# A change to a kernel

A Trainium2 kernel in raw Bass. Each change is traced through the code before it is run; then its result is given, and at the end why.

## The inputs

From the reference program:

~~~python
D_MODEL = 1024
BATCH = 1
SEQ = 1024
DEPTH = 1
DEC_BATCH = 1
DEC_SEQ = 512
PAST_LEN = 128
HEAD_DIM = 64
DA_HEADS = 4
DA_QK = DA_HEADS * 2 * HEAD_DIM
DA_V = DA_HEADS * 2 * HEAD_DIM
WA_Q_HEADS = 8
WA_KV_HEADS = 2
WA_REP = WA_Q_HEADS // WA_KV_HEADS
WA_Q = WA_Q_HEADS * HEAD_DIM
WA_KV = WA_KV_HEADS * HEAD_DIM
WINDOW = 128
BLOCK = 128
C_DA_Q = 0
C_DA_K = C_DA_Q + DA_QK
C_DA_V = C_DA_K + DA_QK
C_WA_Q = C_DA_V + DA_V
C_WA_K = C_WA_Q + WA_Q
C_WA_V = C_WA_K + WA_KV
IN_COLS = C_WA_V + WA_KV
MIX_WIDTH = DA_V + WA_Q
N_BUCKETS = 32
MAX_DISTANCE = 128
N_BIAS_HEADS = DA_HEADS + WA_Q_HEADS
N_EXPERTS = 16
EXPERT_FF = 1024
CAPACITY_FACTOR = 2
RMS_EPS = 1e-6
SUBLN_EPS = 1e-5
kernel_name = "hybrid_diffattn_swa_ec_encoder"
_drawn_inputs = setup_inputs
def setup_inputs(seed: int = 0) -> dict:
    key = jax.random.key(seed)
    ks = jax.random.split(key, 20)
    f32 = jnp.float32
    nrm = lambda k, shape, s: jax.random.normal(k, shape, f32) * s
    return {
        "x_prompt": nrm(ks[0], (BATCH, SEQ, D_MODEL), 1.0),
        "x_sample": nrm(ks[1], (DEC_BATCH, DEC_SEQ, D_MODEL), 1.0),
        "rel_bias": nrm(ks[2], (N_BUCKETS, N_BIAS_HEADS), 0.1),
        "norm1": 1.0 + nrm(ks[3], (DEPTH, D_MODEL), 0.01),
        "w_in": nrm(ks[4], (DEPTH, D_MODEL, IN_COLS), D_MODEL ** -0.5),
        "lam_q1": nrm(ks[5], (DEPTH, HEAD_DIM), 0.1),
        "lam_k1": nrm(ks[6], (DEPTH, HEAD_DIM), 0.1),
        "lam_q2": nrm(ks[7], (DEPTH, HEAD_DIM), 0.1),
        "lam_k2": nrm(ks[8], (DEPTH, HEAD_DIM), 0.1),
        "subln_g": 1.0 + nrm(ks[9], (DEPTH, 2 * HEAD_DIM), 0.01),
        "sink": nrm(ks[10], (DEPTH, WA_Q_HEADS), 0.5),
        "w_o": nrm(ks[11], (DEPTH, MIX_WIDTH, D_MODEL), MIX_WIDTH ** -0.5),
        "norm2": 1.0 + nrm(ks[12], (DEPTH, D_MODEL), 0.01),
        "w_router": nrm(ks[13], (DEPTH, D_MODEL, N_EXPERTS), D_MODEL ** -0.5),
        "w_gate": nrm(ks[14], (DEPTH, N_EXPERTS, D_MODEL, EXPERT_FF), D_MODEL ** -0.5),
        "w_up": nrm(ks[15], (DEPTH, N_EXPERTS, D_MODEL, EXPERT_FF), D_MODEL ** -0.5),
        "w_down": nrm(ks[16], (DEPTH, N_EXPERTS, EXPERT_FF, D_MODEL), EXPERT_FF ** -0.5),
        "final_norm": 1.0 + nrm(ks[17], (D_MODEL,), 0.01),
    }
def setup_inputs(seed=0):
    import zlib
    import numpy as np
    out = dict(_drawn_inputs(seed))
    spreads = {}
    factors = {'norm1': 4.081,
     'lam_q1': 27.413,
     'subln_g': 6.257,
     'sink': 8.0,
     'norm2': 5.886,
     'final_norm': 32.939}
    for name, (base, spread) in spreads.items():
        noise = np.random.default_rng([zlib.crc32(name.encode()), seed]).standard_normal(out[name].shape)
        drawn = base * np.exp(spread * noise) if base else spread * noise
        out[name] = __import__('jax').numpy.asarray(drawn.astype(out[name].dtype))
    for name, factor in factors.items():
        out[name] = (out[name] * factor).astype(out[name].dtype)
    return out
~~~

## The kernel

This version passes the check below. Parts that the changes do not touch are left out, as marked.

~~~python
from contextlib import ExitStack
import math
import numpy as np
import concourse.bass as bass
from concourse import mybir
F32 = mybir.dt.float32
F32R = mybir.dt.float32r
U32 = mybir.dt.uint32
ALU = mybir.AluOpType
ACT = mybir.ActivationFunctionType
AX = mybir.AxisListType
P = 128
D = 1024
KT = D // P
N_PROMPT, N_SAMPLE = 1024, 512
N = N_PROMPT + N_SAMPLE
TILES = N // P
CHUNK = 512
CHUNKS = N // CHUNK
TPC = CHUNK // P
HD = 64
DA_HEADS = 4
WA_PAIRS = 4
IN_COLS = 2304
C_DA_V, C_WA_Q, C_WA_K = 1024, 1536, 2048
SLAB = 256
WINDOW = 128
BUCKETS, MAX_DIST, BIAS_HEADS = 32, 128, 12
DA_ROW = 2 * N_PROMPT
WA_ROW = 4 * P
BIAS_COLS = DA_ROW + WA_ROW
MASKED = -1.0e30
EXPERTS, FF = 16, 1024
CAP_P, CAP_S = 2 * N_PROMPT // EXPERTS, 2 * N_SAMPLE // EXPERTS
SLOTS = CAP_P + CAP_S
HALF_ROW, SAMPLE_ROW = 32, 64
LIST_ROWS = SAMPLE_ROW + EXPERTS
# ... lines 38 to 41 left out
ROUNDS, PROMPT_ROUNDS = TILES // 2, N_PROMPT // P // 2
RMS_EPS, SUBLN_EPS = 1e-6, 1e-5
LAMBDA_INIT = 0.8 - 0.6 * math.exp(-0.3 * 0)
# ... lines 45 to 52 left out
        return stack.enter_context(self.nc.semaphore(name))
def bank(p, b, cols=512, start=0):
    return p.psum[:, b * 512 + start:b * 512 + start + cols]
def transposed_tile(p, b):
    return p.psum[:, b * 512:b * 512 + 1024].rearrange("p (k n) -> p k n", k=KT)
def projections(p):
    nc, d = p.nc, p.dram
# ... lines 60 to 73 stand in the diff
        x_lo = p.sb("x_lo", [P, KT, CHUNK], R, stack=st)
        w_parts = p.sb("w_parts", [P, 2, 2, KT, SLAB], R, stack=st)
        w_hi, w_lo = w_parts[:, :, 0], w_parts[:, :, 1]
        small = p.sb("small", [P, 16], stack=st)
        room = p.mixed[:, :, :].rearrange("p k n -> p (k n)")
        def take(start, *shape):
            dims = dict(zip("abc", shape))
            words = int(np.prod(shape))
            names = " ".join(dims)
            return room[:, start:start + words].rearrange(f"p ({names}) -> p {names}", **dims), start + words
        slab, at = take(0, 2, KT, SLAB)
        q_stage, at = take(at, 2, CHUNK)
# ... lines 86 to 97 stand in the diff
        later_consts = sem("later_consts")
        masked_set = sem("masked_set")
        norm1_loaded = sem("norm1_loaded")
        x_loaded = [sem(f"x_loaded{k}") for k in range(TPC)]
        slab_loaded = [sem(f"slab_loaded{i}") for i in range(2)]
        ident_zeroed = sem("ident_zeroed")
        ident_ready = sem("ident_ready")
# ... lines 105 to 107 left out
        norm1_scaled = sem("norm1_scaled")
        xn_ready = sem("xn_ready")
        x_transposed = sem("x_transposed")
        x_rounded = sem("x_rounded")
        x_split = sem("x_split")
        w_hi_done = sem("w_hi_done")
        w_split = sem("w_split")
        projected = sem("projected")
# ... lines 116 to 118 left out
        bias_made = sem("bias_made")
        bias_kept = sem("bias_kept")
        bias_rows_stored = sem("bias_rows_stored")
        bias_spread = sem("bias_spread")
        lam_step = sem("lam_step")
        lam_exp = sem("lam_exp")
        def ge(eng, s, value):
# ... lines 126 to 139 stand in the diff
                    for t in range(TPC)]
        def used(c, s):
            return GROUPS * c + CREDIT + (groups(s)[-1][0] + 1 if s >= 0 else groups(NS + s)[-1][0] + 1 - GROUPS)
        def w_columns(s):
            return SLAB if s < 8 else P
        with nc.Block() as block:
            @block.sync
            def _(sp):
                def load_x(c, k):
                    t = TPC * c + k
                    ge(sp, x_transposed, 2 * (t - TPC + 1))
                    sp.dma_start(xin[:, k, :], x_v[bass.ds(t, 1)].rearrange("a p n -> (a p) n")
                                 ).then_inc(x_loaded[k], 16)
                def load_slab(c, s):
                    sp.wait_ge(w_split, NS * c + s + 1)
                    kind, col = SLABS[s]
                    if kind == "wq":
                        for g in range(2):
                            for j in range(2):
                                at = j * P + g * HD
                                sp.dma_start(slab[:, s % 2, :, at:at + HD],
                                             w_v[:, :, col + g * 256 + j * HD:col + g * 256 + (j + 1) * HD]
                                             ).then_inc(slab_loaded[s % 2], 16)
                    else:
                        n = w_columns(s)
                        for quarter in range(4):
                            ks = slice(2 * quarter, 2 * quarter + 2)
# ... lines 167 to 177 stand in the diff
                sp.dma_start(p.sink[:, :], d["sink"].partition_broadcast(P)).then_inc(lam_loaded, 16)
                sp.dma_start(p.norm2[:, :], d["norm2"].rearrange("(k p) -> p k", p=P),
# ... lines 180 to 187 stand in the diff
                sp.wait_ge(bias_spread, 16 * BIAS_HEADS)
                sp.wait_ge(later_consts, 16)
            @block.gpsimd
            def _(pool):
                pool.memset(p.minus_half[:, :], -0.5).then_inc(ident_zeroed, 1)
                pool.memset(p.d_eps[:, :], D * RMS_EPS).then_inc(ident_zeroed, 1)
                pool.memset(p.ident[:, :], 0.0).then_inc(ident_zeroed, 1)
                pool.memset(p.o_eps[:, :], P * SUBLN_EPS).then_inc(ident_zeroed, 1)
                pool.wait_ge(ident_zeroed, 4)
                pool.affine_select(out=p.ident[:, :], in_=p.ident[:, :], compare_op=ALU.not_equal, fill=1.0,
                                   base=0, pattern=[[-1, P]], channel_multiplier=1).then_inc(ident_ready, 1)
                def rstd(c, k):
                    t = TPC * c + k
                    pool.wait_ge(squared, t + 1)
                    ge(pool, xn_ready, t - TPC + 1)
                    pool.tensor_tensor(small[:, k:k + 1], small[:, k:k + 1], p.d_eps[:, :], ALU.add
                                       ).then_inc(eps_added, 1)
                    pool.wait_ge(eps_added, t + 1)
                    pool.tensor_tensor(small[:, TPC + k:TPC + k + 1], small[:, k:k + 1], p.minus_half[:, :],
# ... lines 207 to 229 stand in the diff
                            dst = q_v[row, bass.ds(TPC * c, TPC), :, m * P:(m + 1) * P].rearrange("b d q -> d b q")
                            pool.dma_start(dst, q_stage[HD * m:HD * (m + 1), j, :].rearrange("p (b q) -> p b q", q=P)
                                           ).then_inc(q_stored[j], 16)
                over_chunks(pool, body)
                for j in range(2):
                    pool.wait_ge(q_stored[j], 32 * Q_ROWS // 2 * CHUNKS)
            @block.vector
            def _(dve):
                dve.sem_inc(x_split, 4)
                dve.sem_inc(w_split, 2)
                dve.memset(rel[BUCKETS:BUCKETS + 1, :], MASKED).then_inc(masked_set, 1)
                def norm(c, k):
                    dve.wait_ge(rstd_ready, TPC * c + k + 1)
                    dve.scalar_tensor_tensor(xin[:, k, :], xin[:, k, :], small[:, TPC + k:TPC + k + 1], norm1,
                                             ALU.mult, ALU.mult).then_inc(xn_ready, 1)
                def split_xT(c, k):
                    for half in range(2):
                        dve.wait_ge(x_rounded, 2 * (TPC * c + k) + half + 1)
# ... lines 248 to 270 stand in the diff
                    dve.wait_ge(projected, used(c, s - 2))
# ... lines 272 to 290 stand in the diff
                                    own, other = slice(HD * m, HD * (m + 1)), slice(HD * (1 - m), HD * (2 - m))
                                    dst = p.kS[:, 2 * h + m, bass.ds(c * CHUNK, CHUNK)]
                                    last = dve.tensor_tensor(dst[other, :], bank(p, 4 + b)[own, :],
                                                             dst[own, :].bitcast(F32), ALU.subtract)
                                last.then_inc(bank_free[b], 1)
                        if kind == "wk":
                            g, b, use, j = groups(s)[0]
                            for m in range(2):
                                kept += 1
                                dve.wait_ge(part_kept, PARTS * c + kept)
                                own, other = slice(HD * m, HD * (m + 1)), slice(HD * (1 - m), HD * (2 - m))
                                dst = p.wkS[:, m, bass.ds(c * CHUNK, CHUNK)]
                                last = dve.tensor_tensor(dst[other, :], bank(p, 4 + b)[own, :],
                                                         dst[own, :].bitcast(F32), ALU.subtract)
                            last.then_inc(bank_free[b], 1)
                        if kind == "wv":
                            for g, b, use, t in groups(s):
                                kept += 1
                                dve.wait_ge(part_kept, PARTS * c + kept)
# ... lines 310 to 315 stand in the diff
                for i in range(2):
                    act.sem_inc(bank_free[i], 1)
                def square(c, k):
                    t = TPC * c + k
                    act.wait_ge(x_loaded[k], 16 * (c + 1))
                    ge(act, squared, t)
# ... lines 322 to 364 stand in the diff
                                               ).then_inc(bank_free[b], 1)
# ... lines 366 to 393 stand in the diff
                        for i, (lhsT, rhs) in enumerate(passes):
# ... lines 395 to 412 stand in the diff
                        i = s % 2
                        for g, b, use, j in groups(s):
                            cols, toks = slice(j * P, (j + 1) * P), slice(j * P, (j + 1) * P)
                            if kind in ("q", "wq", "k", "wk"):
                                product(b, use, g, c, bank(p, 4 + b), [
                                    (lambda kt: w_hi[:, i, kt, cols], lambda kt: x_hi[:, kt, :]),
# ... lines 419 to 433 stand in the diff
        self.r, self.k = r, k
        self.n = ROUND * r + k
        self.blk = 2 * r + k // 8
        self.differential = k % 2 == 0
        self.row = k % 8 // 2
        self.slot = self.row % 2
        self.stat = k % 8
        self.nth = (ROUND // 2) * r + k // 2
        self.nth_in_slot = 2 * self.blk + self.row // 2
# ... lines 443 to 455 left out
def window_keys(blk):
    right_edge = isinstance(blk, int) and blk in (N_PROMPT // P - 1, TILES - 1)
    first = 0 if at_left_edge(blk) else 1
    return (blk - first) * P, (2 if first == 0 or right_edge else 3) * P
def attention(p):
    nc, d = p.nc, p.dram
    with ExitStack() as st:
# ... lines 463 to 473 left out
        def col(it, name, width=1, at=0):
            c = {"max": 0, "negmax": 2, "sum": 4, "recip": 6, "coef": 8, "sumsq": 9, "rstd": 10}[name] + at
# ... lines 476 to 505 left out
        def ge(eng, s, value):
            if not isinstance(value, int) or value > 0:
                eng.wait_ge(s, value)
        def rounds(eng, step):
# ... lines 510 to 522 left out
        with nc.Block() as block:
            @block.sync
            def _(sp):
# ... lines 526 to 529 left out
                def step(it):
                    ge(sp, q_split, it.n - 1)
                    sp.sem_inc(sp_waits_taken, 1)
                    row = it.row if it.differential else 4 + it.row
                    src = d["q"][row, bass.ds(it.blk, 1)].rearrange("a d n -> (a d) n")
# ... lines 535 to 552 left out
            def _(pool):
                def split_q(it):
                    i = it.k % 2
                    pool.wait_ge(q_rounded, it.n + 1)
                    pool.tensor_tensor(q_parts[:, i, :, 1, :], q_raw[:, i], q_parts[:, i, :, 0, :].bitcast(F32),
                                       ALU.subtract).then_inc(q_split, 1)
                def step(it):
# ... lines 560 to 566 left out
                    pool.tensor_tensor(col(o, "sumsq"), col(o, "sumsq"), p.o_eps[:, :], ALU.add).then_inc(o_eps, 1)
# ... lines 568 to 574 left out
            def _(dve):
                sinks = p.sink[:, :].rearrange("p (m j a) -> p j m a", m=2, a=1)
                negsink = p.negsink[:, :].rearrange("p (m j) -> p j m", m=2)
                def add_bias_and_max(it):
# ... lines 579 to 582 left out
                    else:
# ... lines 584 to 586 left out
                        dve.tensor_copy(logits_wa[:, it.slot, :, 0:1], sinks[:, it.row]).then_inc(sinks_placed, 1)
# ... lines 588 to 602 left out
                    else:
                        dve.scalar_tensor_tensor(col(it, "negmax", 2), col(it, "max", 2), -1.0, negsink[:, it.row, :],
                                                 ALU.mult, ALU.min).then_inc(negmax_ready, 1)
# ... lines 606 to 619 left out
                def combine(it):
# ... lines 621 to 626 left out
                    dve.tensor_scalar(col(it, "coef"), col(it, "sum"), col(it, "recip", 1, 1), p.neglam[:, :],
                                      ALU.mult, ALU.mult).then_inc(coef_ready, 1)
                    dve.wait_ge(coef_ready, it.nth + 1)
                    dve.scalar_tensor_tensor(logits_da[:, it.slot, 0, 0:width], logits_da[:, it.slot, 1, 0:width],
                                             col(it, "coef"), logits_da[:, it.slot, 0, 0:width],
                                             ALU.mult, ALU.add).then_inc(combined, 1)
# ... lines 633 to 644 left out
            def _(act):
                def round_q(it):
# ... lines 647 to 649 left out
                    act.activation(q_parts[:, i, :, 0, :], q_raw[:, i], ACT.Copy).then_inc(q_rounded, 1)
                def evacuate_pT(it):
# ... lines 652 to 654 left out
                    for g in range(2):
                        act.wait_ge(transposed, 2 * it.n + g + 1)
                        dst = pT_da if it.differential else pT_wa
# ... lines 658 to 660 left out
                def square(it):
                    act.wait_ge(pv_done, it.n + 1)
                    act.wait_ge(recip_ready, it.n + 1)
                    ge(act, o_squared, it.nth)
                    act.activation(o_squares[:, :], out_bank(it), ACT.Square, scale=col(it, "recip"),
                                   accum_out=col(it, "sumsq")).then_inc(o_squared, 1)
# ... lines 667 to 676 left out
                def mix(it):
                    act.wait_ge(o_transposed, it.n + 1)
                    row = it.row if it.differential else 4 + it.row
                    act.activation(p.mixed[:, row, bass.ds(it.blk * P, P)], turned_bank(it), ACT.Copy,
                                   scale=p.subg[:, :] if it.differential else 1.0).then_inc(mixed, 1)
# ... lines 682 to 692 left out
            def _(pe):
                def transpose_probs(it):
# ... lines 695 to 702 left out
                    for g in range(2):
                        for b in range(blocks):
                            if it.differential:
                                c = (g * blocks + b) * P
                                src = logits_da[:, it.slot, 0, c:c + P]
                            else:
                                src = logits_wa[:, it.slot, g, 1 + b * P:1 + (b + 1) * P]
                            mm = pe.transpose(bank(p, 4 + g, P, b * P), src, p.ident[:, :])
                        mm.then_inc(transposed, 1)
                def scores(it):
# ... lines 713 to 717 left out
                    for c in range(0, width, 512):
                        w = min(512, width - c)
                        for m in range(2):
                            for part in range(2):
                                k_src = p.kS[:, 2 * it.row + m, k0 + c:k0 + c + w] if it.differential \
                                    else p.wkS[:, m, bass.ds(k0, w)]
                                mm = pe.matmul(bank(p, 2 * m + c // 512, w), q_parts[:, it.k % 2, m, part, :], k_src,
                                               start=(part == 0), stop=(part == 1))
                            if c + w == width:
                                mm.then_inc(scores_ready, 1)
                def transpose_output(it):
                    pe.wait_ge(o_scaled, it.n + 1)
                    ge(pe, mixed, it.n - 1)
                    pe.transpose(turned_bank(it), o_scaled_sb[:, it.k % 4, :], p.ident[:, :]).then_inc(o_transposed, 1)
                def weigh_values(it):
# ... lines 733 to 735 left out
                    if it.differential:
                        for b in range(blocks):
                            if b % (blocks // 2) == 0:
                                pe.wait_ge(pT_ready, 2 * it.n + 1 + b // (blocks // 2))
                            mm = pe.matmul(out_bank(it), pT_da[:, b, :], p.V[:, k0 // P + b, it.row * P:(it.row + 1) * P],
                                           start=(b == 0), stop=(b == blocks - 1))
                    else:
                        for m in range(2):
                            pe.wait_ge(pT_ready, 2 * it.n + 1 + m)
                            for b in range(blocks):
                                v = p.V[:, :, :].rearrange("p t n -> p (t n)")
                                at = (k0 + b * P) * (640 // P) + 512
                                mm = pe.matmul(out_bank(it, m), pT_wa[:, m * blocks + b, :], v[:, bass.ds(at, P)],
                                               start=(b == 0), stop=(b == blocks - 1))
                    mm.then_inc(pv_done, 1)
# ... lines 751 to 759 left out
def output_and_router(p):
# ... lines 761 to 764 left out
    with ExitStack() as st:
# ... lines 766 to 807 left out
        def pairs(eng, step, lags=0):
# ... lines 809 to 817 left out
        def ge(eng, s, value):
            if not isinstance(value, int) or value > 0:
                eng.wait_ge(s, value)
        def rows(v, t):
            return v[bass.ds(t, 1)].rearrange("a p n -> (a p) n")
        with nc.Block() as block:
            @block.sync
            def _(sp):
# ... lines 826 to 850 left out
                for i in range(2):
                    sp.wait_ge(x2_stored[i], 16 * (TILES // 2))
                    sp.wait_ge(xn_stored[i], 16 * (TILES // 2))
            @block.gpsimd
            def _(pool):
                def split_mixed(t, i):
                    pool.wait_ge(mixed_rounded, t + 1)
                    pool.tensor_tensor(mixed_parts[:, i, 1, :, :], p.mixed[:, :, bass.ds(t * P, P)],
                                       mixed_parts[:, i, 0, :, :].bitcast(F32), ALU.subtract).then_inc(mixed_split, 1)
                def step(t, r, i):
# ... lines 861 to 863 left out
                    if there(u):
                        pool.wait_ge(squared, u + 1)
                        pool.tensor_tensor(col(i, 0), col(i, 0), p.d_eps[:, :], ALU.add).then_inc(eps_added, 1)
# ... lines 867 to 871 left out
            def _(pe):
                def product(t, i, c):
# ... lines 874 to 876 left out
                    for j in range(8):
                        if isinstance(t, int) and t == 0 and j % 2 == 0:
                            pe.wait_ge(w_o_split, 4 * c + j // 2 + 1)
                        for k, (a, b) in enumerate(((0, 0), (0, 1), (1, 0))):
                            mm = pe.matmul(bank(p, 2 * i + c), mixed_parts[:, i, a, j, :],
# ... lines 882 to 1011 left out
    at = slice(8 * k, 8 * k + 8)
# ... lines 1013 to 1030 left out
def experts(p):
# ... lines 1032 to 1041 left out
    HALF_KT = KT // 2
# ... lines 1043 to 1085 left out
        x_rounded = sem("x_rounded")
        x_split = sem("x_split")
# ... lines 1088 to 1187 left out
                def split_rest(owner, number, u):
                    for half in range(2):
                        src, _, _ = raw_unit(owner, u, half)
                        ks = slice(HALF_KT * half, HALF_KT * (half + 1))
                        dve.wait_ge(rounded, 2 * number + half + 1)
                        dve.tensor_tensor(parts[:, u % PARTS, 1, ks, :], src,
                                          parts[:, u % PARTS, 0, ks, :].bitcast(F32), ALU.subtract
                                          ).then_inc(split, 1)
# ... lines 1196 to 1306 left out
                def split_rounded(owner, number, u):
                    for half in range(2):
                        src, slot, count = raw_unit(owner, u, half)
                        ks = slice(HALF_KT * half, HALF_KT * (half + 1))
                        if half == 0:
                            act.wait_ge(loaded[slot], 16 * count)
                            past, e = (u - PARTS, owner.e) if u >= PARTS else (u - PARTS + UNITS, owner.e - 1)
                            if past < 8:
                                ge(act, gate_up, 8 * e + past // 2 * 2 + 2)
                            else:
                                ge(act, down, 8 * e + 2 * (past - 8) + 2)
                        act.activation(parts[:, u % PARTS, 0, ks, :], src, ACT.Copy).then_inc(rounded, 1)
# ... lines 1319 to 1512 left out
        p.ident = p.sb("ident", [P, P])
        p.norm2 = p.sb("norm2", [P, KT])
        p.subg = p.sb("subg", [P, 1])
        p.sink = p.sb("sink", [P, 2 * WA_PAIRS])
        p.negsink = p.sb("negsink", [P, 2 * WA_PAIRS])
# ... lines 1518 to 1520 left out
        p.neglam = p.sb("neglam", [P, 1])
# ... lines 1522 to 1527 left out
                p.kS = p.sb("kS", [P, 2 * DA_HEADS, N], F32R, stack=kv)
                p.wkS = p.sb("wkS", [P, 2, N], F32R, stack=kv)
                p.V = p.sb("V", [P, TILES, 640], stack=kv)
# ... lines 1531 to 1536 left out
    half = BUCKETS // 2
# ... lines 1538 to 1544 left out
    onehot = np.zeros((BUCKETS + 1, BIAS_COLS), np.float32)
    rel = np.concatenate([np.arange(DA_ROW) - (N_PROMPT - 1), np.arange(WA_ROW) - (2 * P - 1)])
    onehot[t5_bucket(rel), np.arange(BIAS_COLS)] = 1.0
# ... lines 1548 to 1560 left out
def declare(nc, arrays):
    dram = {k: nc.dram_tensor(f"in_{k}", v.shape, mybir.dt.from_np(v.dtype), kind="ExternalInput").ap()
            for k, v in arrays.items()}
    dram["y"] = nc.dram_tensor("y", (N, D), F32, kind="ExternalOutput").ap()
    dram["da_rows"] = nc.dram_tensor("da_rows", (DA_HEADS, P * DA_ROW), F32, kind="Internal").ap()
    dram["wa_rows"] = nc.dram_tensor("wa_rows", (2 * WA_PAIRS, P * WA_ROW), F32, kind="Internal").ap()
    dram["bias_rows"] = nc.dram_tensor("bias_rows", (BIAS_HEADS, BIAS_COLS), F32, kind="Internal").ap()
    dram["q"] = nc.dram_tensor("q", (8, TILES, HD, 2 * P), F32, kind="Internal").ap()
    dram["x2"] = nc.dram_tensor("x2", (N, D), F32, kind="Internal").ap()
    dram["xn"] = nc.dram_tensor("xn", (N, D), F32, kind="Internal").ap()
# ... lines 1571 to 1580 left out
~~~

## The check

Each version is built for the chip and then run in the instruction-level simulator with its race detector on. The run must end, and the outputs must be finite and agree with the reference within bounds. A version can fail by a data race, a semaphore race, a deadlock, NaN or inf, wrong values, a read of memory that it has not written, or a refusal by the build. The simulator fills memory that was never written with NaN and refuses most reads of bytes that still belong to an earlier tile. The race detector takes semaphore waits and drains, with what follows from them, as order. Queue order serves between TensorE's matmuls and transposes, except in the row-tile case below; on another engine it does not order a compute instruction's write after an earlier compute instruction's read, whatever the distance. It also counts as data races, when nothing orders them, two engines on one PSUM bank and 32-partition quadrant, reads included; two matmuls from different row tiles of one tiling mode into one bank and quadrant; and two Pool instructions in which different Q7 cores both read or both write the same 16 partitions, the cores being counted from each operand's start partition. A wait on an engine's compute instruction covers its earlier compute instructions. Most reads of SBUF or PSUM bytes last written under another tensor's name are refused, padding included.

## Change 1, to the kernel above

~~~diff
--- before.py
+++ after.py
@@ -60,14 +60,15 @@
     w_v = d["w_in"].rearrange("(k p) n -> p k n", p=P)
     x_v = d["x"].rearrange("(t p) n -> t p n", p=P)
     q_v = d["q"]
-    SLABS = [("q", 0), ("q", 256), ("k", 512), ("k", 768), ("wq", C_WA_Q), ("wq", C_WA_Q + P),
-             ("v", C_DA_V), ("v", C_DA_V + SLAB), ("wk", C_WA_K), ("wv", C_WA_K + P)]
+    SLABS = [("v", C_DA_V), ("v", C_DA_V + SLAB), ("q", 0), ("q", 256), ("k", 512), ("k", 768),
+             ("wq", C_WA_Q), ("wq", C_WA_Q + P), ("wk", C_WA_K), ("wv", C_WA_K + P)]
     NS = len(SLABS)
     Q_ROWS = 8
     BANK_USES = (13, 12)
     GROUPS = sum(BANK_USES)
     CREDIT = GROUPS
     PARTS = 2 * 4 + 2 + 4
+    BIAS_AFTER = {2: (0, 1), 3: (2, 3), 4: (4,)}
     with ExitStack() as st:
         R = F32R
         x_hi = p.sb("x_hi", [P, KT, CHUNK], R, stack=st)
@@ -86,12 +87,13 @@
         xin, at = take(at, TPC, D)
         squares, at = take(at, D)
         norm1, at = take(at, D)
-        scratch = p.V[:, :, :].rearrange("p t n -> p (t n)")
-        onehot = scratch[0:BUCKETS + 1, 0:BIAS_COLS]
-        bias_rows = scratch[0:BIAS_HEADS, BIAS_COLS:2 * BIAS_COLS]
-        lamv = scratch[:, 2 * BIAS_COLS:2 * BIAS_COLS + 4 * HD].rearrange("p (i n) -> p i n", i=4)
-        lam_products = scratch[:, 2 * BIAS_COLS + 4 * HD:2 * BIAS_COLS + 6 * HD]
-        rel = scratch[0:BUCKETS + 1, 2 * BIAS_COLS + 6 * HD:2 * BIAS_COLS + 6 * HD + BIAS_HEADS]
+        lamv, at = take(at, 4, HD)
+        lam_products, at = take(at, 2 * HD)
+        rel, at = take(at, BIAS_HEADS)
+        rel = rel[0:BUCKETS + 1, :]
+        scratch = p.V[:, TPC:TILES, :].rearrange("p t n -> p (t n)")
+        bias_rows = scratch[0:BIAS_HEADS, 0:BIAS_COLS]
+        onehot = scratch[0:BUCKETS + 1, BIAS_COLS:2 * BIAS_COLS]
         sem = lambda name: p.sem(name, st)
         consts_loaded = sem("consts_loaded")
         lam_loaded = sem("lam_loaded")
@@ -126,14 +128,13 @@
             if not isinstance(value, int) or value > 0:
                 eng.wait_ge(s, value)
         def over_chunks(eng, body):
-            with eng.Fori(0, CHUNKS - 1) as c:
-                body(c, True)
-            body(CHUNKS - 1, False)
+            for c in range(CHUNKS):
+                body(c, c < CHUNKS - 1)
         def groups(s):
-            if s < 6:
-                return [(2 * s + j, j, s, j) for j in range(2)]
+            if s < 2:
+                return [(4 * s + t, t % 2, 2 * s + t // 2, t) for t in range(TPC)]
             if s < 8:
-                return [(12 + 4 * (s - 6) + t, t % 2, 6 + 2 * (s - 6) + t // 2, t) for t in range(TPC)]
+                return [(8 + 2 * (s - 2) + j, j, 4 + (s - 2), j) for j in range(2)]
             if s == 8:
                 return [(20, 0, 10, 0)]
             return [(21 + t, (t + 1) % 2, (10 + (t + 1) // 2) if (t + 1) % 2 == 0 else 10 + t // 2, t)
@@ -167,11 +168,13 @@
                             sp.dma_start(slab[:, s % 2, ks, 0:n], w_v[:, ks, col:col + n]
                                          ).then_inc(slab_loaded[s % 2], 16)
                 load_x(0, 0)
+                sp.dma_start(norm1, d["norm1"].partition_broadcast(P)).then_inc(norm1_loaded, 16)
+                load_slab(0, 0)
+                for k in range(1, TPC):
+                    load_x(0, k)
+                load_slab(0, 1)
                 sp.dma_start(onehot, d["onehot"]).then_inc(consts_loaded, 16)
                 sp.dma_start(rel[0:BUCKETS, :], d["rel_bias"]).then_inc(consts_loaded, 16)
-                sp.dma_start(norm1, d["norm1"].partition_broadcast(P)).then_inc(norm1_loaded, 16)
-                for k in range(1, TPC):
-                    load_x(0, k)
                 for i, name in enumerate(("lam_q1", "lam_k1", "lam_q2", "lam_k2")):
                     sp.dma_start(lamv[:, i, :], d[name].partition_broadcast(P)).then_inc(lam_loaded, 16)
                 sp.dma_start(p.subg[:, :], d["subln_g"].rearrange("(p a) -> p a", a=1)).then_inc(lam_loaded, 16)
@@ -180,8 +183,9 @@
                              allow_slow_non_contiguous=True).then_inc(later_consts, 16)
                 def body(c, more):
                     for s in range(NS):
-                        load_slab(c, s)
-                        if s == 1 and more:
+                        if c or s >= 2:
+                            load_slab(c, s)
+                        if s == 2 and more:
                             for k in range(TPC):
                                 load_x(c + 1, k)
                 over_chunks(sp, body)
@@ -207,23 +211,26 @@
                                        ALU.pow).then_inc(rstd_ready, 1)
                 for k in range(TPC):
                     rstd(0, k)
-                pool.wait_ge(bias_kept, BIAS_COLS // 512)
-                pool.dma_start(d["bias_rows"], bias_rows).then_inc(bias_rows_stored, 16)
-                pool.wait_ge(bias_rows_stored, 16)
-                for h in range(BIAS_HEADS):
-                    if h < DA_HEADS:
-                        dst = d["da_rows"][h].rearrange("(p c) -> p c", c=DA_ROW)
-                        src = d["bias_rows"][h, 0:DA_ROW]
-                    else:
-                        dst = d["wa_rows"][h - DA_HEADS].rearrange("(p c) -> p c", c=WA_ROW)
-                        src = d["bias_rows"][h, DA_ROW:BIAS_COLS]
-                    pool.dma_start(dst, src.partition_broadcast(P)).then_inc(bias_spread, 16)
+                def spread_bias():
+                    pool.wait_ge(bias_kept, BIAS_COLS // 512)
+                    pool.dma_start(d["bias_rows"], bias_rows).then_inc(bias_rows_stored, 16)
+                    pool.wait_ge(bias_rows_stored, 16)
+                    for h in range(BIAS_HEADS):
+                        if h < DA_HEADS:
+                            dst = d["da_rows"][h].rearrange("(p c) -> p c", c=DA_ROW)
+                            src = d["bias_rows"][h, 0:DA_ROW]
+                        else:
+                            dst = d["wa_rows"][h - DA_HEADS].rearrange("(p c) -> p c", c=WA_ROW)
+                            src = d["bias_rows"][h, DA_ROW:BIAS_COLS]
+                        pool.dma_start(dst, src.partition_broadcast(P)).then_inc(bias_spread, 16)
                 def body(c, more):
                     for row in range(Q_ROWS):
                         if row == Q_ROWS // 2 and more:
                             for k in range(TPC):
                                 rstd(c + 1, k)
-                        s = row // 2 if row < 4 else row // 2 + 2
+                        if row == Q_ROWS // 2 and c == 0:
+                            spread_bias()
+                        s = row // 2 + 2 if row < 4 else row // 2 + 4
                         _, b, use, j = groups(s)[row % 2]
                         pool.wait_ge(bank_free[b], BANK_USES[b] * c + use + 2)
                         for m in range(2):
@@ -248,23 +255,18 @@
                         ks, cols = slice(4 * half, 4 * half + 4), slice(k * P, (k + 1) * P)
                         dve.tensor_tensor(x_lo[:, ks, cols], transposed_tile(p, 2 * (k % 2))[:, ks, :],
                                           x_hi[:, ks, cols].bitcast(F32), ALU.subtract).then_inc(x_split, 1)
-                dve.wait_ge(norm1_loaded, 16)
-                dve.tensor_scalar(norm1, norm1, math.sqrt(D), None, ALU.mult).then_inc(norm1_scaled, 1)
-                dve.wait_ge(norm1_scaled, 1)
-                for k in range(TPC):
-                    norm(0, k)
-                dve.wait_ge(lam_loaded, 16 * 6)
-                for i in range(2):
-                    dve.tensor_tensor_reduce(lam_products[:, HD * i:HD * (i + 1)], lamv[:, 2 * i, :],
-                                             lamv[:, 2 * i + 1, :], 1.0, 0.0, ALU.mult, ALU.add,
-                                             small[:, 8 + i:9 + i]).then_inc(lam_step, 1)
-                dve.wait_ge(lam_exp, 1)
-                dve.tensor_scalar(p.neglam[:, :], small[:, 11:12], small[:, 10:11], LAMBDA_INIT,
-                                  ALU.subtract, ALU.subtract).then_inc(lam_step, 1)
-                dve.tensor_scalar(p.subg[:, :], p.subg[:, :], math.sqrt(P) * (1.0 - LAMBDA_INIT), None,
-                                  ALU.mult).then_inc(lam_step, 1)
-                dve.tensor_scalar(p.negsink[:, :], p.sink[:, :], -1.0, None, ALU.mult).then_inc(lam_step, 1)
-                dve.wait_ge(consts_loaded, 16 * 2)
+                def lambdas():
+                    dve.wait_ge(lam_loaded, 16 * 6)
+                    for i in range(2):
+                        dve.tensor_tensor_reduce(lam_products[:, HD * i:HD * (i + 1)], lamv[:, 2 * i, :],
+                                                 lamv[:, 2 * i + 1, :], 1.0, 0.0, ALU.mult, ALU.add,
+                                                 small[:, 8 + i:9 + i]).then_inc(lam_step, 1)
+                    dve.wait_ge(lam_exp, 1)
+                    dve.tensor_scalar(p.neglam[:, :], small[:, 11:12], small[:, 10:11], LAMBDA_INIT,
+                                      ALU.subtract, ALU.subtract).then_inc(lam_step, 1)
+                    dve.tensor_scalar(p.subg[:, :], p.subg[:, :], math.sqrt(P) * (1.0 - LAMBDA_INIT), None,
+                                      ALU.mult).then_inc(lam_step, 1)
+                    dve.tensor_scalar(p.negsink[:, :], p.sink[:, :], -1.0, None, ALU.mult).then_inc(lam_step, 1)
                 def split_rest(c, s):
                     n = w_columns(s)
                     dve.wait_ge(w_hi_done, NS * c + s + 1)
@@ -272,19 +274,33 @@
                     dve.tensor_tensor(w_lo[:, s % 2, :, 0:n], slab[:, s % 2, :, 0:n],
                                       w_hi[:, s % 2, :, 0:n].bitcast(F32), ALU.subtract).then_inc(w_split, 1)
                 def body(c, more):
-                    split_rest(c, 0)
-                    for k in range(TPC):
-                        split_xT(c, k)
+                    if c == 0:
+                        dve.wait_ge(norm1_loaded, 16)
+                        dve.tensor_scalar(norm1, norm1, math.sqrt(D), None, ALU.mult).then_inc(norm1_scaled, 1)
+                        dve.wait_ge(norm1_scaled, 1)
+                        norm(0, 0)
+                        split_rest(0, 0)
+                        norm(0, 1)
+                        for k in range(TPC):
+                            split_xT(0, k)
+                            if k + 2 < TPC:
+                                norm(0, k + 2)
+                    else:
+                        split_xT(c, TPC - 1)
                     kept = 0
                     for s in range(NS):
                         kind, _ = SLABS[s]
-                        if more and 0 <= s - 3 < TPC:
-                            norm(c + 1, s - 3)
+                        if c == 0 and s == 1:
+                            lambdas()
+                        if more and 0 <= s - 4 < TPC:
+                            norm(c + 1, s - 4)
                         if s < NS - 1:
                             split_rest(c, s + 1)
+                        elif more:
+                            split_rest(c + 1, 0)
                         if kind == "k":
                             for g, b, use, j in groups(s):
-                                h = 2 * (s - 2) + j
+                                h = 2 * (s - 4) + j
                                 for m in range(2):
                                     kept += 1
                                     dve.wait_ge(part_kept, PARTS * c + kept)
@@ -310,6 +326,8 @@
                                 dst = p.V[:, bass.ds(TPC * c + t, 1), 512:640]
                                 dve.tensor_tensor(dst, bank(p, 4 + b, P, P).unsqueeze(1), dst, ALU.add
                                                   ).then_inc(bank_free[b], 1)
+                                if more and t:
+                                    split_xT(c + 1, t - 1)
                 over_chunks(dve, body)
             @block.scalar
             def _(act):
@@ -322,43 +340,47 @@
                     ge(act, rstd_ready, t)
                     act.activation(squares, xin[:, k, :], ACT.Square, accum_out=small[:, k:k + 1]
                                    ).then_inc(squared, 1)
-                for k in range(TPC):
-                    square(0, k)
-                    for n in ((), (0, 1), (2, 3), (4,))[k]:
-                        act.wait_ge(bias_made, n + 1)
-                        act.activation(bias_rows[:, n * 512:(n + 1) * 512], bank(p, 6 + n % 2)[0:BIAS_HEADS, :],
-                                       ACT.Copy).then_inc(bias_kept, 1)
-                act.wait_ge(lam_step, 2)
-                act.activation(small[:, 10:12], small[:, 8:10], ACT.Exp).then_inc(lam_exp, 1)
-                act.wait_ge(bias_rows_stored, 16)
-                act.wait_ge(lam_step, 3)
+                def keep_bias(n):
+                    act.wait_ge(bias_made, n + 1)
+                    act.activation(bias_rows[:, n * 512:(n + 1) * 512], bank(p, 6 + n % 2)[0:BIAS_HEADS, :],
+                                   ACT.Copy).then_inc(bias_kept, 1)
+                def round_xT(c, k):
+                    if c:
+                        act.wait_ge(projected, CREDIT + GROUPS * (c - 1) + groups(NS - 1)[k][0] + 1)
+                    for half in range(2):
+                        act.wait_ge(x_transposed, 2 * (TPC * c + k) + half + 1)
+                        ks, cols = slice(4 * half, 4 * half + 4), slice(k * P, (k + 1) * P)
+                        act.activation(x_hi[:, ks, cols], transposed_tile(p, 2 * (k % 2))[:, ks, :], ACT.Copy
+                                       ).then_inc(x_rounded, 1)
                 def split_rounded(c, s):
                     n = w_columns(s)
                     act.wait_ge(slab_loaded[s % 2], 64 * (NS // 2 * c + s // 2 + 1))
                     act.wait_ge(projected, used(c, s - 2))
                     act.activation(w_hi[:, s % 2, :, 0:n], slab[:, s % 2, :, 0:n], ACT.Copy).then_inc(w_hi_done, 1)
                 def body(c, more):
-                    split_rounded(c, 0)
-                    act.wait_ge(projected, used(c, -1))
-                    for k in range(TPC):
-                        for half in range(2):
-                            act.wait_ge(x_transposed, 2 * (TPC * c + k) + half + 1)
-                            ks, cols = slice(4 * half, 4 * half + 4), slice(k * P, (k + 1) * P)
-                            act.activation(x_hi[:, ks, cols], transposed_tile(p, 2 * (k % 2))[:, ks, :], ACT.Copy
-                                           ).then_inc(x_rounded, 1)
+                    if c == 0:
+                        square(0, 0)
+                        split_rounded(0, 0)
+                        for k in range(1, TPC):
+                            square(0, k)
+                            round_xT(0, k - 1)
+                    if c == 1:
+                        act.wait_ge(bias_rows_stored, 16)
                     for s in range(NS):
                         kind, _ = SLABS[s]
-                        if more and 0 <= s - 2 < TPC:
-                            square(c + 1, s - 2)
-                        if s < NS - 1:
-                            split_rounded(c, s + 1)
+                        if more and 0 <= s - 3 < TPC:
+                            square(c + 1, s - 3)
                         if s == NS - 1:
                             for i in range(2):
                                 act.wait_ge(q_stored[i], 32 * (Q_ROWS // 2 * c + Q_ROWS // 2))
+                        if 0 < s < NS - 1:
+                            split_rounded(c, s + 1)
+                        elif s and more:
+                            split_rounded(c + 1, 0)
                         for g, b, use, j in groups(s):
                             act.wait_ge(projected, CREDIT + GROUPS * c + g + 1)
                             if kind in ("q", "wq"):
-                                row = 2 * s + j if kind == "q" else 4 + 2 * (s - 4) + j
+                                row = 2 * (s - 2) + j if kind == "q" else 4 + 2 * (s - 6) + j
                                 if row // 2:
                                     act.wait_ge(q_stored[j], 32 * (Q_ROWS // 2 * c + row // 2))
                                 act.activation(q_stage[:, j, :], bank(p, 4 + b), ACT.Copy, scale=HD ** -0.5
@@ -366,28 +388,40 @@
                             elif kind in ("k", "wk"):
                                 for m in range(2):
                                     own = slice(HD * m, HD * (m + 1))
-                                    dst = p.kS[:, 2 * (2 * (s - 2) + j) + m, bass.ds(c * CHUNK, CHUNK)] \
+                                    dst = p.kS[:, 2 * (2 * (s - 4) + j) + m, bass.ds(c * CHUNK, CHUNK)] \
                                         if kind == "k" else p.wkS[:, m, bass.ds(c * CHUNK, CHUNK)]
                                     act.activation(dst[own, :], bank(p, 4 + b)[own, :], ACT.Copy
                                                    ).then_inc(part_kept, 1)
                             elif kind == "v":
-                                act.activation(p.V[:, bass.ds(TPC * c + j, 1), (s - 6) * SLAB:(s - 5) * SLAB],
+                                act.activation(p.V[:, bass.ds(TPC * c + j, 1), s * SLAB:(s + 1) * SLAB],
                                                bank(p, 4 + b, SLAB).unsqueeze(1), ACT.Copy).then_inc(bank_free[b], 1)
+                                if s == 0 and j == 0:
+                                    round_xT(c, TPC - 1)
+                                    split_rounded(c, 1)
                             else:
                                 act.activation(p.V[:, bass.ds(TPC * c + j, 1), 512:640],
                                                bank(p, 4 + b, P).unsqueeze(1), ACT.Copy).then_inc(part_kept, 1)
+                                if more and j:
+                                    round_xT(c + 1, j - 1)
+                        if c == 0 and s in BIAS_AFTER:
+                            for n in BIAS_AFTER[s]:
+                                keep_bias(n)
+                        if c == 0 and s == 2:
+                            act.wait_ge(lam_step, 2)
+                            act.activation(small[:, 10:12], small[:, 8:10], ACT.Exp).then_inc(lam_exp, 1)
                 over_chunks(act, body)
             @block.tensor
             def _(pe):
                 pe.sem_inc(projected, CREDIT)
-                pe.wait_ge(consts_loaded, 16 * 2)
-                pe.wait_ge(masked_set, 1)
-                for n in range(BIAS_COLS // 512):
+                pe.wait_ge(ident_ready, 1)
+                def make_bias(n):
+                    if n == 0:
+                        pe.wait_ge(consts_loaded, 16 * 2)
+                        pe.wait_ge(masked_set, 1)
                     if n >= 2:
                         pe.wait_ge(bias_kept, n - 1)
-                    pe.matmul(bank(p, 6 + n % 2)[0:BIAS_HEADS, :], rel[:, :], onehot[:, n * 512:(n + 1) * 512],
+                    pe.matmul(bank(p, 6 + n % 2)[0:BIAS_HEADS, :], rel, onehot[:, n * 512:(n + 1) * 512],
                               start=True, stop=True).then_inc(bias_made, 1)
-                pe.wait_ge(ident_ready, 1)
                 def product(b, use, g, c, out, passes):
                     pe.wait_ge(bank_free[b], BANK_USES[b] * c + use + 1)
                     for kt in range(KT):
@@ -395,18 +429,20 @@
                             mm = pe.matmul(out, lhsT(kt), rhs(kt), start=(kt == 0 and i == 0),
                                            stop=(kt == KT - 1 and i == len(passes) - 1))
                     mm.then_inc(projected, 1)
+                def transpose_x(c, k):
+                    t = TPC * c + k
+                    pe.wait_ge(xn_ready, t + 1)
+                    dst = transposed_tile(p, 2 * (k % 2))
+                    for kt in range(KT):
+                        if kt % 4 == 0:
+                            pe.wait_ge(x_split, 2 * t + kt // 4 + 1)
+                        mm = pe.transpose(dst[:, kt, :], xin[:, k, kt * P:(kt + 1) * P], p.ident[:, :])
+                        if kt % 4 == 3:
+                            mm.then_inc(x_transposed, 1)
                 def body(c, more):
-                    for k in range(TPC):
-                        t = TPC * c + k
-                        pe.wait_ge(xn_ready, t + 1)
-                        dst = transposed_tile(p, 2 * (k % 2))
-                        for kt in range(KT):
-                            if kt % 4 == 0:
-                                pe.wait_ge(x_split, 2 * t + kt // 4 + 1)
-                            mm = pe.transpose(dst[:, kt, :], xin[:, k, kt * P:(kt + 1) * P], p.ident[:, :])
-                            if kt % 4 == 3:
-                                mm.then_inc(x_transposed, 1)
-                    pe.wait_ge(x_split, 2 * TPC * (c + 1) + 4)
+                    if c == 0:
+                        transpose_x(0, 0)
+                        transpose_x(0, 1)
                     for s in range(NS):
                         kind, _ = SLABS[s]
                         pe.wait_ge(w_split, NS * c + s + 3)
@@ -419,15 +455,26 @@
                                     (lambda kt: w_hi[:, i, kt, cols], lambda kt: x_lo[:, kt, :]),
                                     (lambda kt: w_lo[:, i, kt, cols], lambda kt: x_hi[:, kt, :])])
                             elif kind == "v":
+                                if s == 0:
+                                    pe.wait_ge(x_split, 2 * (TPC * c + j + 1) + 4)
                                 product(b, use, g, c, bank(p, 4 + b, SLAB), [
                                     (lambda kt: x_hi[:, kt, toks], lambda kt: w_hi[:, i, kt, :]),
                                     (lambda kt: x_hi[:, kt, toks], lambda kt: w_lo[:, i, kt, :]),
                                     (lambda kt: x_lo[:, kt, toks], lambda kt: w_hi[:, i, kt, :])])
+                                if s == 0 and j == 0 and c == 0:
+                                    transpose_x(c, 2)
+                                if s == 0 and j == (1 if c == 0 else 0):
+                                    transpose_x(c, TPC - 1)
                             else:
                                 out = bank(p, 4 + b, 2 * P).rearrange("p (h n) -> p h n", h=2)
                                 product(b, use, g, c, out, [
                                     (lambda kt: x_hi[:, kt, toks], lambda kt: w_parts[:, i, :, kt, 0:P]),
                                     (lambda kt: x_lo[:, kt, toks], lambda kt: w_parts[:, i, :, kt, 0:P])])
+                                if more and j:
+                                    transpose_x(c + 1, j - 1)
+                        if c == 0 and s in BIAS_AFTER:
+                            for n in BIAS_AFTER[s]:
+                                make_bias(n)
                 over_chunks(pe, body)
 class Item:
     def __init__(self, r, k):
~~~

### Trace

1. Hunks, in order.
   - SLABS order becomes v, v, q, q, k, k, wq, wq, wk, wv. `BIAS_AFTER` is added.
   - `lamv`, `lam_products` and `rel` move into `room`. `bias_rows` and `onehot` move to tiles 4..11 of `p.V`.
   - `over_chunks` is unrolled, and `groups` is renumbered.
   - SP: loads are reordered. Slabs 0 and 1 are prefetched, and `load_x(c + 1, k)` is issued at s == 2.
   - Pool: `spread_bias` moves to row 4 of chunk 0. The row-to-slab map changes.
   - DVE: `lambdas()` goes to s == 1 of chunk 0. The norms, `split_xT` and `split_rest` are interleaved.
   - ACT: `keep_bias`, `round_xT` and the lambda Exp move inside the slab loop.
   - PE: `make_bias` and `transpose_x` move inside the slab loop. Banks 0-3 hold transposes, 4-5 products, 6-7 bias.

2. Does `room` hold the moved buffers? slab 2·8·256 = 4096, q_stage 1024, xin 4096, squares 1024, norm1 1024, together 11264 words. Adding lamv 256, lam_products 128 and rel 12 gives 11660. `p.mixed` is declared in a left-out line; its uses index 8 rows by N tokens, which is 12288 words, so this fits. `scratch` is 8·640 = 5120 words, exactly 2·BIAS_COLS. Chunk 0 writes V tiles 0..3 only, so it does not touch the scratch.

3. Is the group numbering dense? s = 0,1 give g 0..7 with uses 0..3 on both banks. s = 2..7 give g 8..19 with uses 4..9. s = 8 gives g 20, bank 0, use 10. s = 9 gives g 21..24: bank 1 uses 10, 11 and bank 0 uses 11, 12. Bank 0 has 13 uses and bank 1 has 12, matching `BANK_USES`.

4. Does `rel` have all of its rows before PE reads it? Rows 0..31 come from the DMA counted in `consts_loaded`, and row 32 from the memset counted in `masked_set`. `make_bias(0)` waits for both. That closes the read.

5. SP prefetch. `load_slab(0, 0)` waits for `w_split` at 1 and `load_slab(0, 1)` at 2; `dve.sem_inc(w_split, 2)` meets both. `load_slab(0, 2)` waits for 3, so for split 0. In the body `if c or s >= 2` avoids a duplicate. The count 64·(s // 2 + 1) per slot still agrees with four DMAs of 16 each.

6. First part of chunk 0 on all engines.
   - ACT: square 0, split_rounded(0,0), square 1, round_xT 0, square 2, round_xT 1, square 3, round_xT 2.
   - DVE: norm 0, split_rest(0,0), norm 1, split_xT 0, norm 2, split_xT 1, norm 3, split_xT 2, split_xT 3.
   - PE: transposes 0 and 1, then s = 0 with `w_split` ≥ 3, meaning two credits plus one split.
   - PE product j=0 waits for `x_split` ≥ 6, which is credit 4 plus tile 0. Transpose 2 follows, product j=1 waits for 8, then transpose 3 follows.
   - ACT's round_xT 2 needs transpose 2, which product j=0 precedes; that product's bank has its credit. ACT's round_xT 3 comes after evacuating j=0 and needs transpose 3, which follows product j=1 on bank 5, also credited.
   - This stretch makes progress, and the transposes in banks 0-3 are ordered by `x_split`.

7. DVE's slab loop, c = 0. At s = 0, `split_rest(0, 1)` waits for `w_hi_done` ≥ 2. ACT supplies that with `split_rounded(c, 1)` after the first V evacuation. `w_split` becomes 4: two credits and splits 0 and 1.

8. At s = 1 DVE runs `if c == 0 and s == 1: lambdas()` before the line `split_rest(c, s + 1)`. Does `lambdas` wait for something that needs split 2? It waits for `lam_loaded` 96 (SP issues these DMAs before its body: four lam vectors, subln_g and sink), issues two reduces, then meets `dve.wait_ge(lam_exp, 1)`.

9. Who increments `lam_exp`? The only printed increment is ACT's, under `if c == 0 and s == 2:`, placed after the `for g, b, use, j in groups(s)` loop of s = 2. The old increment in ACT's prologue was removed. Before it, ACT must pass `act.wait_ge(projected, CREDIT + GROUPS * c + g + 1)` for g = 8 and 9, so `projected` ≥ 34 and 35. It must also pass `keep_bias(0)` and `keep_bias(1)`, which need PE's `make_bias` at the end of PE's s = 2.

10. When can PE reach `projected` 34? PE does g 0..7 in s = 0,1, bringing `projected` to 33. At s = 2 it executes `pe.wait_ge(w_split, NS * c + s + 3)`, that is ≥ 5. `w_split` stands at 4 and its fifth increment comes from `split_rest(0, 2)`. That call sits in DVE's s = 1 iteration, behind `lambdas()`.

11. Could the count be reached otherwise? Each `split_rest` adds 1 and the initial credit is 2; no other printed line increments `w_split`. Could ACT skip ahead? Its queue is in order and the Exp follows the waits. At s = 1 ACT does `split_rounded(0, 2)`, giving `w_hi_done` 3, and evacuates g 4..7; at s = 2 it does `split_rounded(0, 3)`. That one waits for slab 3, whose load needs `w_split` ≥ 4, which is met, and then for `projected` of s = 1, which is also met. ACT then stops at `projected` ≥ 34.

12. The cycle is DVE waits for `lam_exp` → ACT waits for `projected` 34 → PE waits for `w_split` 5 → DVE. It holds on every schedule, since each link is program order on one queue plus a single source of increments.

13. Remaining places, briefly. `round_xT(c + 1, j - 1)` waits for the wv product that read those x_hi columns, and `split_xT` follows `x_rounded`. ACT waits for `bias_rows_stored` at c == 1 before overwriting scratch. Squares at s = 3..6 and norms at s = 4..7 are fed by Pool at row 4, without another cycle. No unordered access appears in the part before the stall.

14. Forecast: the deadlock in chunk 0 between slabs 1 and 2 is certain and comes before the later-chunk accesses. Nothing in the prologue gives an earlier race or a refused operand. The run should stop with DVE, ACT and PE waiting on each other.

Verdict before the run: it deadlocks (chance of passing: 3 in 100).

### Result

The version deadlocked.

~~~text
DeadlockException: Deadlock detected!
simulate(): machine quiescent with 13 timeline(s) still parked — deadlock:
  Core 0: PE waits for DVE, DVE waits for ACT, ACT waits for PE.
  The program has branches, so an instruction said to be still to come may never run.
  Core 0: PE is stuck at I-1303 (EventSemaphore, just before kernel.py:429): w_split (Sem122) is 4 and must be >= 5. DVE I-436 (TensorTensor, kernel.py:274) would add 1, but comes 4 instructions after I-431, where DVE is stuck; 27 more instructions would add to it.
  Core 0: DVE is stuck at I-431 (TensorScalarPtr, kernel.py:265): lam_exp (Sem134) is 0 and must be >= 1. ACT I-721 (Activation, kernel.py:411) would add 1, but comes 4 instructions after I-
~~~

## Trying a fix

Steps 8 to 12 found this cycle. PE's line is w_split 4 of 5, DVE's is lam_exp 0 of 1; ACT's own line is cut. The Exp must precede ACT's slab-2 waits: after slab 1 it needs only `projected` 33 and `lam_step` 2.

~~~diff
--- before.py
+++ after.py
@@ -407,5 +407,5 @@
                             for n in BIAS_AFTER[s]:
                                 keep_bias(n)
-                        if c == 0 and s == 2:
+                        if c == 0 and s == 1:
                             act.wait_ge(lam_step, 2)
                             act.activation(small[:, 10:12], small[:, 8:10], ACT.Exp).then_inc(lam_exp, 1)
~~~

PE finishes slab 1 with `w_split` at 4, so ACT reaches the Exp without split 2, and DVE's two reduces come before its `lam_exp` wait. DVE then performs split 2 and PE passes 5. The Exp keeps both its semaphores and its columns of `small`, so no new race is expected. The remaining risk is a fault in the bias spread, the chunk hand-over or left-out lines that the stall hid; the printed counts there agree. Chance of passing: 87 in 100.

The patched version passed the check.

The pass confirms that issuing the Exp one slab earlier breaks the cycle, and that the rest of change 1 runs clean in the simulator; the patched version was not run on a chip. The patch cures the fault: it removes no wait and adds none, and it keeps the interleaving. ACT may now hold at `lam_step` before its slab-2 work. Moving DVE's `lambdas()` call to s == 2 would break this cycle too, since split 2 would then precede the wait for `lam_exp`; that version was not run.

## Why change 1 failed

Each engine's wait blocks its own later instructions, so a wait must not stand in front of work that its supplier needs; the rule comes from the code. A chip would hang too, since the waits are unsatisfiable, which the Trainium skill's page "Debugging Trainium Hangs" names as a usual cause. Not run on a chip.

The kernel before change 1 was protected because ACT issued this Exp in its prologue, before any slab work.

The trace in hindsight. Steps 8 to 12 decided it, and they hold. The message is cut off before any value of `projected`, which follows from the code. Step 2 rested on the left-out declaration of `p.mixed` for the size of `room`. The patched version has the same layout, and its simulator pass settles that doubt for the check only. It likewise supports step 13's view that the remaining interleaving holds no further cycle.

To carry over. When work is moved from an engine's prologue into interleaved loops, pair each cross-engine wait with the loop trip that supplies its increment. Then check that the supplier can reach that trip without anything queued behind the waiting instruction.
